# A change to a kernel

A Trainium2 kernel in Tile for eight cores. Each change is traced through the code before it is run; then its result is given, and at the end why.

## The inputs

From the reference program:

~~~python
D_MODEL = 1024
BATCH = 1
SEQ = 1024
DEPTH = 2
GRID_W = 64
CTX_LEN = 256
HEAD_DIM = 64
N_Q_HEADS = 16
N_KV_HEADS = 4
Q_PER_KV = N_Q_HEADS // N_KV_HEADS
D_ATTN = N_Q_HEADS * HEAD_DIM
D_KV = N_KV_HEADS * HEAD_DIM
D_LRU = D_MODEL
LRU_BLOCKS = 16
LRU_BLOCK = D_LRU // LRU_BLOCKS
CONV_W = 4
CONV_PAD_LEFT = 2
LRU_C = 8.0
ROPE_THETA = 10000.0
Q_BLOCK = 128
EPS = 1e-6
D_IN = 2 * D_ATTN + 2 * D_KV + 2 * D_LRU + 2 * D_MODEL
kernel_name = "hybrid_gqa_rglru_dit_trunk"
_drawn_inputs = setup_float32
def setup_float32(seed: int = 0) -> dict:
    key = jax.random.key(0)
    ks = jax.random.split(key, 20)
    def nrm(k, shape, s):
        return jax.random.normal(k, shape, jnp.float32) * s
    a0 = jax.random.uniform(ks[14], (DEPTH, 2, D_LRU), jnp.float32, minval=0.9, maxval=0.999)
    return {
        "x": nrm(ks[0], (BATCH, SEQ, D_MODEL), 1.0),
        "c": nrm(ks[1], (BATCH, D_MODEL), 1.0),
        "ctx": nrm(ks[2], (BATCH, CTX_LEN, D_MODEL), 1.0),
        "c_ctx": nrm(ks[3], (D_MODEL,), 1.0),
        "norm_g": 1.0 + nrm(ks[4], (DEPTH, D_MODEL), 0.05),
        "w_mod": nrm(ks[5], (DEPTH, D_MODEL, 3 * D_MODEL), 0.5 * D_MODEL ** -0.5),
        "b_mod": nrm(ks[6], (DEPTH, 3 * D_MODEL), 0.01),
        "w_in": nrm(ks[7], (DEPTH, D_MODEL, D_IN), D_MODEL ** -0.5),
        "q_norm_g": 1.0 + nrm(ks[8], (DEPTH, HEAD_DIM), 0.05),
        "k_norm_g": 1.0 + nrm(ks[9], (DEPTH, HEAD_DIM), 0.05),
        "conv_w": nrm(ks[10], (DEPTH, CONV_W, D_LRU), CONV_W ** -0.5),
        "conv_b": nrm(ks[11], (DEPTH, D_LRU), 0.01),
        "lru_gate_w": nrm(ks[12], (DEPTH, 2, 2, LRU_BLOCKS, LRU_BLOCK, LRU_BLOCK), LRU_BLOCK ** -0.5),
        "lru_gate_b": nrm(ks[13], (DEPTH, 2, 2, D_LRU), 0.01),
        "lru_lambda": jnp.log(a0) - jnp.log1p(-a0),
        "w_a_out": nrm(ks[15], (DEPTH, D_ATTN, D_MODEL), D_ATTN ** -0.5),
        "w_b_out": nrm(ks[16], (DEPTH, D_LRU, D_MODEL), D_LRU ** -0.5),
        "w_out": nrm(ks[17], (DEPTH, D_MODEL, D_MODEL), D_MODEL ** -0.5),
    }
def setup_float32(seed=0):
    import zlib
    import numpy as np
    out = dict(_drawn_inputs(seed))
    spreads = {}
    factors = {'ctx': 6.576,
     'c_ctx': 3.161,
     'norm_g': 3.872,
     'b_mod': 5.01,
     'q_norm_g': 8.0,
     'k_norm_g': 8.0,
     'conv_b': 8.0,
     'lru_gate_b': 8.0}
    for name, (base, spread) in spreads.items():
        noise = np.random.default_rng([zlib.crc32(name.encode()), seed]).standard_normal(out[name].shape)
        drawn = base * np.exp(spread * noise) if base else spread * noise
        out[name] = __import__('jax').numpy.asarray(drawn.astype(out[name].dtype))
    for name, factor in factors.items():
        out[name] = (out[name] * factor).astype(out[name].dtype)
    return out
def setup_inputs():
    return {k: jnp.asarray(v).astype(jnp.bfloat16) for k, v in setup_float32(0).items()}
~~~

## The kernel

This version passes the check below.

~~~python
import numpy as np
import concourse.bass as bass
from concourse import mybir
AF = mybir.ActivationFunctionType
OP = mybir.AluOpType
AX = mybir.AxisListType
F32 = mybir.dt.float32
F16 = mybir.dt.float16
BF = mybir.dt.bfloat16
I32 = mybir.dt.int32
G8 = [list(range(8))]
EPS = 1e-6
def input_shard_spec():
    ax = ("core_a", "core_b", "hbm")
    return {"x": (None, ax, None), "ctx": (None, ax, None)}
def _rope_tables():
    freqs = 10000.0 ** (-np.arange(16, dtype=np.float64) / 16)
    p = np.arange(128)
    tab = np.zeros((128, 8, 2, 32), np.float32)
    for t in range(8):
        rows = 2 * t + p // 64
        cols = p % 64
        ang = np.concatenate([rows[:, None] * freqs, cols[:, None] * freqs], 1)
        tab[:, t, 0] = np.cos(ang)
        tab[:, t, 1] = np.sin(ang)
    return tab.reshape(128, 512)
def kernel(tc, ins, outs):
    nc = tc.nc
    pid = nc.sync.partition_id()
    kvh = pid // 2
    V, S, P, T = nc.vector, nc.scalar, nc.gpsimd, nc.tensor
    def after(inst, dep):
        tc.add_manual_dep(
            inst.ins, dep.ins.name,
            mybir.DependencyInfo(mybir.DependencyClass.Sync, mybir.DependencyReason.DATA),
            reason="keep the exchange ahead of the bulk load",
        )
    id32_d = nc.inline_tensor(np.eye(128, dtype=np.float32), name="id32c")
    rope_d = nc.inline_tensor(_rope_tables(), name="ropec")
    from contextlib import ExitStack
    from itertools import islice
    with ExitStack() as st:
        sb = st.enter_context(tc.sbuf_pool(name="sb", bufs=1))
        sb3 = st.enter_context(tc.sbuf_pool(name="sb3", bufs=3))
        sb2 = st.enter_context(tc.sbuf_pool(name="sb2", bufs=2))
        ps_1 = st.enter_context(tc.psum_pool(name="ps_1", bufs=3))
        ps_2 = st.enter_context(tc.psum_pool(name="ps_2", bufs=2))
        ps_p = st.enter_context(tc.psum_pool(name="ps_p", bufs=3))
        ps_t = ps_1
        sbp = st.enter_context(tc.sbuf_pool(name="sbp", bufs=6))
        def wv(*streams):
            live = [[g, n, 0] for g, n in streams]
            while live:
                x = min(live, key=lambda e: (e[2] + 0.5) / e[1])
                x[2] += 1
                if next(x[0], x) is x:
                    live.remove(x)
                else:
                    yield
        def weave(*streams):
            for _ in wv(*streams):
                pass
        def pj():
            return ps_p.tile([128, 512], F32, name="pj", tag="pj")
        def s1t():
            return ps_1.tile([128, 512], F32, name="s1", tag="s1")
        def s2t():
            return ps_2.tile([128, 2, 256], F32, name="s2")
        csl = bass.ds(pid * 128, 128)
        prc = sb.tile([16, 128], BF, name="prc")
        pra = sb.tile([22, 128], BF, name="pra")
        prb = sb.tile([22, 128], BF, name="prb")
        id32 = sb.tile([128, 128], F32, name="id32")
        id16 = sb.tile([128, 128], F16, name="id16")
        idb = sb.tile([128, 128], BF, name="idb")
        xin = sb.tile([128, 1024], BF, name="xin", tag="zaA")
        cin = sb.tile([32, 1024], BF, name="cin", tag="zaB")
        wmod = [sb.tile([128, 8, 3, 128], BF, name=f"wmod{l}", tag="tr" if l == 0 else "a") for l in range(2)]
        rope = sb.tile([128, 8, 2, 32], F32, name="rope")
        gqk = sb.tile([128, 2, 2, 64], F32, name="gqk")
        gqkb = sb.tile([128, 2, 2, 64], BF, name="gqkb")
        def load_wmod(l):
            wm = ins["w_mod"][l].rearrange("(k p) c -> p k c", p=128)
            return [nc.sync.dma_start(out=wmod[l][:, :, t, :], in_=wm[:, :, bass.ds(pid * 128 + t * 1024, 128)]) for t in range(3)]
        warm = sb.tile([128, 1], F32, name="warm")
        V.memset(warm[:], 0.0)
        S.activation(warm[:], warm[:], AF.Tanh)
        nc.scalar.dma_start(out=xin[:], in_=ins["x"][0])
        load_wmod(0)
        nc.scalar.dma_start(out=id32[:], in_=id32_d[:, :])
        nc.scalar.dma_start(out=cin[:], in_=ins["ctx"][0])
        nc.scalar.dma_start(out=prc[0:8, :], in_=ins["c"][0].rearrange("(k p) -> k p", p=128))
        nc.scalar.dma_start(out=prc[8:16, :], in_=ins["c_ctx"].rearrange("(k p) -> k p", p=128))
        nc.sync.dma_start(out=pra[16:22, :], in_=ins["b_mod"].rearrange("l (t c) -> (l t) c", t=3)[:, csl])
        nc.sync.dma_start(out=pra[0:16, :], in_=ins["norm_g"].rearrange("l (k p) -> (l k) p", p=128))
        def load_cols(l, dep1=None, dep2=None):
            wi = ins["w_in"][l].rearrange("(k p) c -> p k c", p=128)
            wt = sb.tile([128, 8, 384], BF, name="wt")
            wu = sb.tile([128, 8, 256], BF, name="wu")
            def ld(dst, src, dep=None):
                i = nc.sync.dma_start(out=dst, in_=src)
                if dep is not None:
                    after(i, dep)
            ld(wt[:, :, 64:128], wi[:, :, bass.ds(kvh * 64 + 1024, 64)])
            ld(wt[:, :, 0:64], wi[:, :, bass.ds(kvh * 64 + 1280, 64)])
            def rest():
                ld(wt[:, :, 128:256], wi[:, :, bass.ds(pid * 128, 128)], dep1)
                ld(wt[:, :, 256:384], wi[:, :, bass.ds(pid * 128 + 1536, 128)], dep1)
            def rest2(dep2):
                ld(wu[:, :, 0:128], wi[:, :, bass.ds(pid * 128 + 2560, 128)], dep2)
                ld(wu[:, :, 128:256], wi[:, :, bass.ds(pid * 128 + 3584, 128)], dep2)
            if dep1 is None:
                rest()
                rest2(None)
            return wt, wu, rest, rest2
        def load_big(l, deps):
            wi = ins["w_in"][l].rearrange("(k p) c -> p k c", p=128)
            ws = []
            for src, dep in zip((wi[:, :, 4608:5632], wi[:, :, 5632:6656],
                        ins["w_b_out"][l].rearrange("(k p) c -> p k c", p=128),
                        ins["w_a_out"][l].rearrange("(k p) c -> p k c", p=128),
                        ins["w_out"][l].rearrange("(k p) c -> p k c", p=128)), deps):
                w = sb3.tile([128, 8, 1024], BF, name="big")
                after(nc.sync.dma_start(out=w[:], in_=src), dep)
                ws.append(w)
            return ws
        cols = load_cols(0, dep1=True)
        nc.sync.dma_start(out=prb[0:8, :], in_=ins["conv_w"].rearrange("l j c -> (l j) c")[:, csl])
        nc.sync.dma_start(out=prb[8:10, :], in_=ins["conv_b"][:, csl])
        nc.sync.dma_start(out=prb[10:18, :], in_=ins["lru_gate_b"].rearrange("l d g c -> (l d g) c")[:, csl])
        nc.sync.dma_start(out=prb[18:22, :], in_=ins["lru_lambda"].rearrange("l d c -> (l d) c")[:, csl])
        nc.sync.dma_start(out=rope[:], in_=rope_d[:, :].rearrange("p (t s f) -> p t s f", t=8, s=2))
        nc.sync.dma_start(out=gqkb[:, 0, :, :], in_=ins["k_norm_g"][:, :].partition_broadcast(128))
        nc.sync.dma_start(out=gqkb[:, 1, :, :], in_=ins["q_norm_g"][:, :].partition_broadcast(128))
        def newton(y, x, shape, tag):
            c = 0.703952253
            t = sb.tile(shape, F32, name=tag)
            V.tensor_scalar(out=t[:].bitcast(I32), in0=x.bitcast(I32), scalar1=1, scalar2=None, op0=OP.arith_shift_right)
            V.tensor_scalar(out=y.bitcast(I32), in0=t[:].bitcast(I32), scalar1=-1.0, scalar2=1595932665.0, op0=OP.mult, op1=OP.add)
            for m, a in ((-1.0, 2.38924456), (-0.5 * c * c * c, 1.5 * c)):
                V.tensor_tensor(out=t[:], in0=y, in1=y, op=OP.mult)
                V.scalar_tensor_tensor(out=t[:], in0=t[:], scalar=m, in1=x, op0=OP.mult, op1=OP.mult)
                V.scalar_tensor_tensor(out=y, in0=t[:], scalar=a, in1=y, op0=OP.add, op1=OP.mult)
        ones = sb.tile([128, 128], BF, name="ones")
        xT = sb.tile([128, 8, 160], F32, name="xT0")
        xsq = sb.tile([128, 8, 160], BF, name="xsq", tag="zsB")
        rb = sb.tile([128, 160], F32, name="rb")
        xv = sb.tile([128, 160], F32, name="xv")
        pa = sb.tile([128, 38], F32, name="pa")
        modall = [sb.tile([128, 8, 3, 2], F32, name=f"modall{l}") for l in range(2)]
        s4 = sb.tile([128, 8, 2, 2], F16, name="s4")
        Gm, Sh, Gt = [], [], []
        def rsqrt_norm(xsq):
            p = s1t()
            for k in range(8):
                T.matmul(p[:, 0:160], lhsT=ones[:], rhs=xsq[:, k, :], start=k == 0, stop=k == 7)
            V.tensor_scalar(out=xv[:], in0=p[:, 0:160], scalar1=1.0 / 1024, scalar2=EPS, op0=OP.mult, op1=OP.add)
            newton(rb[:], xv[:], [128, 160], "xnt")
        def times_rb(out, x):
            for eng, a, b in ((V, 0, 2), (P, 6, 8), (V, 2, 4), (V, 4, 6)):
                eng.tensor_tensor(out=out[:, a:b, :], in0=x[:, a:b, :], in1=rb[:].unsqueeze(1).to_broadcast([128, b - a, 160]), op=OP.mult)
        def mod_mm(l):
            mp = pj()
            for t in range(3):
                for k in range(8):
                    T.matmul(mp[:, t * 4:t * 4 + 4], lhsT=wmod[l][:, k, t, :], rhs=s4[:, k, :, :], start=k == 0, stop=k == 7)
            ms = sb.tile([128, 3, 2], F32, name=f"ms{l}")
            V.tensor_reduce(out=ms[:], in_=mp[:, 0:12].rearrange("p (t c h) -> p t c h", t=3, c=2), op=OP.add, axis=AX.X)
            V.tensor_tensor(out=ms[:], in0=ms[:], in1=pa[:, 32 + 3 * l:35 + 3 * l].unsqueeze(2).to_broadcast([128, 3, 2]), op=OP.add)
            return ms
        def mod_gather(l, ms):
            with tc.collective(replica_groups=G8, shared_outs=[modall[l][:]], sems=1) as cc:
                inc = cc.remote_dma_broadcast_einops(modall[l][:], ms[:], remote_sem=cc.sems[0], repeat="R p t c -> S p R t c")
                trig = cc.last_trigger
                cc.wait_inc(cc.sems[0], inc, acquire=[modall[l][:]])
            return trig
        def mod_use(l):
            g = sb.tile([128, 8, 2], F32, name=f"gm{l}")
            V.scalar_tensor_tensor(out=g[:], in0=modall[l][:, :, 1, :], scalar=1.0, in1=pa[:, 16 + 8 * l:24 + 8 * l].unsqueeze(2).to_broadcast([128, 8, 2]), op0=OP.add, op1=OP.mult)
            Gm.append(g)
            Sh.append(modall[l][:, :, 0, :])
        def mod_gate(l):
            gt = sb.tile([128, 8, 2], F32, name=f"gt{l}")
            V.tensor_scalar(out=gt[:], in0=modall[l][:, :, 2, :], scalar1=0.25, scalar2=None, op0=OP.mult)
            Gt.append(gt)
        def bc32(ap):
            return ap.unsqueeze(2).to_broadcast([128, 8, 32])
        def send_h(Hown):
            hall = sb.tile([128, 8, 8, 160], F16, name="hall", tag="hall")
            with tc.collective(replica_groups=G8, shared_outs=[hall[:]], sems=1) as cc:
                inc = cc.remote_dma_broadcast_einops(hall[:], Hown[:], remote_sem=cc.sems[0], repeat="R p k f -> S p R k f")
                trig = cc.last_trigger
                cc.wait_inc(cc.sems[0], inc, acquire=[hall[:]])
            return hall, trig
        ET = mybir.EngineType
        order = {ET.PE, ET.DVE, ET.Activation}
        with tc.manual_schedule(engines=order):
            V.memset(ones[:], 1.0)
            V.tensor_copy(idb[:], id32[:])
            xq = [ps_1.tile([128, 1024], BF, name="xq", tag="s1") for _ in range(2)]
            for k in range(8):
                T.transpose(xq[k // 4][:, (k % 4) * 128:(k % 4 + 1) * 128], xin[:, k * 128:(k + 1) * 128], idb[:])
            xqv = [x[:, 0:512].rearrange("p (k f) -> p k f", k=4) for x in xq]
            S.activation(xsq[:, 0:4, 0:128], xqv[0], AF.Square)
            V.tensor_copy(xT[:, 4:8, 0:128], xqv[1])
            S.activation(xsq[:, 4:8, 0:128], xqv[1], AF.Square)
            V.tensor_copy(xT[:, 0:4, 0:128], xqv[0])
            cq = ps_1.tile([128, 1024], BF, name="xq", tag="s1")
            for k in range(8):
                T.transpose(cq[:, k * 32:(k + 1) * 32], cin[:, k * 128:(k + 1) * 128], idb[0:32, 0:32])
            cqv = cq[:, 0:256].rearrange("p (k f) -> p k f", k=8)
            S.activation(xsq[:, :, 128:160], cqv, AF.Square)
            V.tensor_copy(xT[:, :, 128:160], cqv)
            pa_ps = ps_t.tile([128, 1024], BF, name="tp", tag="s1")
            T.transpose(pa_ps[:, 0:16], prc[:, :], idb[0:16, 0:16])
            V.tensor_copy(pa[:, 0:16], pa_ps[:, 0:16])
            ct = sb.tile([128, 16], F32, name="ct")
            S.activation(ct[:], pa[:, 0:16], AF.Tanh, scale=0.5)
            cs = sb.tile([128, 16], F32, name="cs")
            V.scalar_tensor_tensor(out=cs[:], in0=ct[:], scalar=1.0, in1=pa[:, 0:16], op0=OP.add, op1=OP.mult)
            V.tensor_scalar(out=cs[:], in0=cs[:], scalar1=0.5, scalar2=None, op0=OP.mult)
            csv = cs[:].rearrange("p (c k) -> p k c", c=2)
            V.tensor_copy(s4[:, :, :, 0], csv)
            V.tensor_tensor(out=s4[:, :, :, 1], in0=csv, in1=s4[:, :, :, 0], op=OP.subtract)
            rsqrt_norm(xsq)
            pa_ps = ps_t.tile([128, 1024], BF, name="tp", tag="s1")
            T.transpose(pa_ps[:, 0:22], pra[:, :], idb[0:22, 0:22])
            V.tensor_copy(pa[:, 16:38], pa_ps[:, 0:22])
            ms0 = mod_mm(0)
            xn = sb.tile([128, 8, 160], F32, name="xn", tag="m1")
            times_rb(xn, xT)
        mtrig = mod_gather(0, ms0)
        with tc.manual_schedule(engines=order):
            mod_use(0)
            h = sb.tile([128, 8, 160], F16, name="hown")
            for k in range(8):
                if k < 5:
                    h_last = V.tensor_scalar(out=h[:, k, 0:128], in0=xn[:, k, 0:128], scalar1=Gm[0][:, k, 0:1], scalar2=Sh[0][:, k, 0:1], op0=OP.mult, op1=OP.add)
                else:
                    S.activation(h[:, k, 0:128], xn[:, k, 0:128], AF.Identity, scale=Gm[0][:, k, 0:1], bias=Sh[0][:, k, 0:1])
            hc_t = sb.tile([128, 8, 32], F32, name="hc_t")
            P.tensor_tensor(out=hc_t[:], in0=xn[:, :, 128:160], in1=bc32(Gm[0][:, :, 1]), op=OP.mult)
            P.tensor_tensor(out=h[:, :, 128:160], in0=hc_t[:], in1=bc32(Sh[0][:, :, 1]), op=OP.add)
        hall, trig = send_h(h)
        V.tensor_copy(id16[:], id32[:])
        mod_gate(0)
        for dst, src in ((cols[0][:, :, 128:256], 0), (cols[0][:, :, 256:384], 1536)):
            after(nc.sync.dma_start(out=dst, in_=ins["w_in"][0].rearrange("(k p) c -> p k c", p=128)[:, :, bass.ds(pid * 128 + src, 128)]), trig)
        cols[3](trig)
        lg = sb.tile([128, 8, 128], BF, name="lg")
        V.memset(lg[:], 0.0)
        for b in range(2):
            after(nc.sync.dma_start(out=lg[b * 64:b * 64 + 64, :, b * 64:b * 64 + 64], in_=ins["lru_gate_w"].rearrange("l d g h i j -> h i (l d g) j")[bass.ds(pid * 2 + b, 1)][0]), trig)
        for i in load_wmod(1):
            after(i, trig)
        big = load_big(0, [trig] * 5)
        after(V.tensor_copy(gqk[:], gqkb[:]), h_last)
        V.tensor_scalar(out=gqk[:, 1, :, :], in0=gqk[:, 1, :, :], scalar1=0.125, scalar2=None, op0=OP.mult)
        def tables(l, eng, eng2, dep=None):
            def aft(i):
                if dep is not None:
                    after(i, dep)
            A = sb.tile([128, 9, 2, 64], F32, name="tabA")
            B = sb.tile([128, 8, 2, 64], F32, name="tabB")
            ng = sb.tile([128, 2, 64], F32, name="ng")
            aft(eng.tensor_scalar(out=ng[:], in0=gqk[:, :, l, :], scalar1=-1.0, scalar2=0.0, op0=OP.mult, op1=OP.add))
            aft(eng.tensor_copy(A[:, 8, :, :], gqk[:, :, l, :]))
            for w in range(2):
                g = gqk[:, w, l, :]
                for hf in range(2):
                    cc_ = rope[:, :, 0, hf * 16:hf * 16 + 16]
                    sn_ = rope[:, :, 1, hf * 16:hf * 16 + 16]
                    for s in range(2):
                        o = hf * 32 + s * 16
                        op_ = hf * 32 + (1 - s) * 16
                        gp = (ng[:, w, :] if s == 0 else g)[:, op_:op_ + 16]
                        aft(eng.tensor_tensor(out=A[:, 0:8, w, o:o + 16], in0=cc_, in1=g[:, o:o + 16].unsqueeze(1).to_broadcast([128, 8, 16]), op=OP.mult))
                        aft(eng2.tensor_tensor(out=B[:, :, w, o:o + 16], in0=sn_, in1=gp.unsqueeze(1).to_broadcast([128, 8, 16]), op=OP.mult))
            return A, B
        tab = tables(0, V, P)
        upad = sb.tile([128, 1286], F16, name="upad")
        for a, b in ((0, 2), (258, 261), (1285, 1286)):
            V.memset(upad[:, a:b], 0.0)
        V.memset(upad[:, 772:773], 0.0)
        vaug = sb.tile([128, 10, 65], F16, name="vaug")
        V.memset(vaug[:, :, 64:65], 1.0)
        kat = sb.tile([128, 10, 128], F16, name="kat")
        V.memset(kat[:, :, 127:128], 1.0)
        pb_ps = ps_t.tile([128, 1024], BF, name="tp", tag="s1")
        T.transpose(pb_ps[:, 0:22], prb[:, :], idb[0:22, 0:22])
        pb = sb.tile([128, 22], F32, name="pb")
        after(V.tensor_copy(pb[:], pb_ps[:, 0:22]), h_last)
        dconv = sb.tile([128, 8, 128], F16, name="dconv")
        for q in range(8):
            P.tensor_scalar(out=dconv[:, q, :], in0=id16[:], scalar1=pb[:, q:q + 1], scalar2=0.0, op0=OP.mult, op1=OP.add)
        lam = pb[:, 18:22]
        spa = sb.tile([128, 4], F32, name="spa")
        spb = sb.tile([128, 4], F32, name="spb")
        spc = sb.tile([128, 3, 4], F32, name="spc")
        S.activation(spa[:], lam, AF.Abs)
        S.activation(spa[:], spa[:], AF.Exp, scale=-1.0)
        S.activation(spa[:], spa[:], AF.Ln, bias=1.0)
        S.activation(warm[:], spa[:, 0:1], AF.Tanh)
        V.tensor_scalar(out=spb[:], in0=lam, scalar1=-1.0, scalar2=0.0, op0=OP.mult, op1=OP.max)
        V.tensor_tensor(out=spa[:], in0=spa[:], in1=spb[:], op=OP.add)
        V.tensor_scalar(out=spc[:, 0, :], in0=spa[:], scalar1=-4.0, scalar2=None, op0=OP.mult)
        V.tensor_scalar(out=spc[:, 1, :], in0=spa[:], scalar1=2.0, scalar2=None, op0=OP.mult)
        hgb = sb.tile([128, 8], F32, name="hgb")
        V.tensor_scalar(out=hgb[:], in0=pb[:, 10:18], scalar1=0.5, scalar2=None, op0=OP.mult)
        for l in range(2):
            last = l == 1
            tabA, tabB = tab
            wt, wu = cols[0], cols[1]
            wgA, wgB, wb, wa, wo = big
            n = 128 if last else 160
            i0 = 2 if last else 0
            hcx = sb.tile([128, 8, 256], F16, name="hcx", tag="w")
            V.tensor_copy(hcx[:].rearrange("p k (r f) -> p k r f", r=8), hall[:, :, :, 128:160].rearrange("p r k f -> p k r f"))
            def htile(i, k):
                return hall[:, i - 2, k, 0:128] if i >= 2 else hcx[:, k, i * 128:(i + 1) * 128]
            def hchunk(cn, k):
                return hcx[:, k, :] if cn == 0 else hall[:, 4 * (cn - 1):4 * cn, k, 0:128]
            ssk = sb.tile([128, 10], F32, name="ssk")
            kr = sb.tile([128, 10, 64], F32, name="kr")
            rvk = sb.tile([128, 10], F32, name="rvk")
            rk = sb.tile([128, 10], F32, name="rk")
            kaT = sb.tile([128, 1280], F16, name="kaT")
            def tpt():
                return ps_t.tile([128, 1024], F16, name="tp", tag="s1")
            def kvproj(tl):
                nt, i = len(tl), tl[0]
                p = s1t()
                pv = p[:].rearrange("p (t c) -> p t c", c=128)
                for t, ii in enumerate(tl):
                    for k in range(8):
                        T.matmul(pv[:, t, :], lhsT=htile(ii, k), rhs=wt[:, k, 0:128], start=k == 0, stop=k == 7)
                ks = pv[:, 0:nt, 64:128]
                sq = sb2.tile([128, 4, 64], F32, name="sqk")
                S.activation(sq[:, 0:nt, :], ks, AF.Square)
                V.tensor_reduce(out=ssk[:, i:i + nt], in_=sq[:, 0:nt, :], op=OP.add, axis=AX.X)
                V.tensor_scalar(out=rvk[:, i:i + nt], in0=ssk[:, i:i + nt], scalar1=1.0 / 64, scalar2=EPS, op0=OP.mult, op1=OP.add)
                newton(rk[:, i:i + nt], rvk[:, i:i + nt], [128, nt], f"rkt{i}")
                S.copy(vaug[:, i:i + nt, 0:64], pv[:, 0:nt, 0:64])
                if i < 2:
                    V.tensor_tensor(out=kr[:, 0:2, :], in0=ks, in1=tabA[:, 8, 0, :].unsqueeze(1).to_broadcast([128, 2, 64]), op=OP.mult)
                else:
                    t2 = sb2.tile([128, 4, 64], F32, name="t2")
                    V.tensor_tensor(out=kr[:, i:i + 4, :], in0=ks, in1=tabA[:, i - 2:i + 2, 0, :], op=OP.mult)
                    kv5 = ks.rearrange("p t (x s f) -> p t x s f", x=2, s=2)
                    tb5 = tabB[:, i - 2:i + 2, 0, :].rearrange("p t (x s f) -> p t x s f", x=2, s=2)
                    t5 = t2[:].rearrange("p t (x s f) -> p t x s f", x=2, s=2)
                    for s in range(2):
                        V.tensor_tensor(out=t5[:, :, :, s, :], in0=kv5[:, :, :, 1 - s, :], in1=tb5[:, :, :, s, :], op=OP.mult)
                    P.tensor_tensor(out=kr[:, i:i + 4, :], in0=kr[:, i:i + 4, :], in1=t2[:], op=OP.add)
                V.tensor_tensor(out=kr[:, i:i + nt, :], in0=kr[:, i:i + nt, :], in1=rk[:, i:i + nt].unsqueeze(2).to_broadcast([128, nt, 64]), op=OP.mult)
                P.tensor_copy(kat[:, i:i + nt, 0:64], kr[:, i:i + nt, :])
                V.tensor_tensor(out=kat[:, i:i + nt, 64:127], in0=kr[:, i:i + nt, 0:63], in1=kat[:, i:i + nt, 0:63], op=OP.subtract)
            def ktrans(tl):
                nt, i = len(tl), tl[0]
                tp = tpt()
                for t in range(nt):
                    T.transpose(tp[:, t * 128:(t + 1) * 128], kat[:, i + t, :], id16[:])
                S.copy(kaT[:, i * 128:(i + nt) * 128], tp[:, 0:nt * 128])
            ssq = sb.tile([128, 10, 2], F32, name="ssq")
            qr = sb.tile([128, 10, 2, 64], F32, name="qr", tag="m1")
            qat = sb.tile([128, 10, 2, 128], F16, name="qat")
            P.memset(qat[:, :, :, 127], 0.0)
            QF = {}
            sga = sb.tile([128, 10, 128], F16, name="sga")
            def qproj(i):
                p = pj()
                pv = p[:].rearrange("p (t c) -> p t c", c=256)
                for t in range(2):
                    for k in range(8):
                        T.matmul(pv[:, t, :], lhsT=htile(i + t, k), rhs=wt[:, k, 128:384], start=k == 0, stop=k == 7)
                    yield
                qs = pv[:, :, 0:128]
                sq = sb2.tile([128, 4, 64], F32, name="sqk")
                S.activation(sq[:].rearrange("p (t h) d -> p t (h d)", t=2), qs, AF.Square)
                V.tensor_reduce(out=ssq[:, i:i + 2, :], in_=sq[:].rearrange("p (t h) d -> p t h d", t=2), op=OP.add, axis=AX.X)
                q4 = qs.rearrange("p t (h d) -> p t h d", h=2)
                if i < 2:
                    for t in range(2):
                        V.tensor_tensor(out=qr[:, t, :, :], in0=q4[:, t, :, :], in1=tabA[:, 8, 1, :].unsqueeze(1).to_broadcast([128, 2, 64]), op=OP.mult)
                else:
                    t2 = sb2.tile([128, 4, 64], F32, name="t2")
                    for t in range(2):
                        ti = i - 2 + t
                        V.tensor_tensor(out=qr[:, i + t, :, :], in0=q4[:, t, :, :], in1=tabA[:, ti, 1, :].unsqueeze(1).to_broadcast([128, 2, 64]), op=OP.mult)
                        s6 = q4[:, t, :, :].rearrange("p h (x s f) -> p h x s f", x=2, s=2)
                        t6 = t2[:, 2 * t:2 * t + 2, :].rearrange("p h (x s f) -> p h x s f", x=2, s=2)
                        b6 = tabB[:, ti, 1, :].rearrange("p (x s f) -> p x s f", x=2, s=2)
                        for s in range(2):
                            V.tensor_tensor(out=t6[:, :, :, s, :], in0=s6[:, :, :, 1 - s, :], in1=b6[:, :, s, :].unsqueeze(1).to_broadcast([128, 2, 2, 16]), op=OP.mult)
                    P.tensor_tensor(out=qr[:, i:i + 2, :, :].rearrange("p t h d -> p (t h) d"), in0=qr[:, i:i + 2, :, :].rearrange("p t h d -> p (t h) d"), in1=t2[:], op=OP.add)
                S.activation(sga[:, i:i + 2, :], pv[:, :, 128:256], AF.Tanh, scale=0.5)
                V.scalar_tensor_tensor(out=sga[:, i:i + 2, :], in0=sga[:, i:i + 2, :], scalar=1.0, in1=pv[:, :, 128:256], op0=OP.add, op1=OP.mult)
                yield
            def qfinish(tl):
                a, b = tl[0], tl[-1] + 1
                m = b - a
                rv = sb.tile([128, 4, 2], F32, name="rvq")
                V.tensor_scalar(out=rv[:, 0:m, :], in0=ssq[:, a:b, :], scalar1=1.0 / 64, scalar2=EPS, op0=OP.mult, op1=OP.add)
                rq = sb.tile([128, 4, 2], F32, name="rq")
                newton(rq[:, 0:m, :], rv[:, 0:m, :], [128, m, 2], f"rqt{m}")
                V.tensor_tensor(out=qat[:, a:b, :, 0:64], in0=qr[:, a:b, :, :], in1=rq[:, 0:m, :].unsqueeze(3).to_broadcast([128, m, 2, 64]), op=OP.mult)
                V.tensor_copy(qat[:, a:b, :, 64:127], qat[:, a:b, :, 0:63])
                yield
                QF[tl[0]] = prep2(tl, S.copy if tl is g0 else V.tensor_copy)
                yield
            ztok = sb.tile([128, 10, 128], F16, name="ztok")
            nm = sb.tile([128, 10, 3, 2], F32, name="nm")
            def pass1(tiles, keych):
                grp = g2 if tiles[0] < 2 else (g0 if tiles[0] < 6 else g1)
                ng_ = len(grp)
                for i in tiles:
                    t = i - grp[0]
                    for cn, (k0, kn) in enumerate(keych):
                        for hd in range(2):
                            pr = s1t()
                            c = (hd * ng_ + t) * 128
                            T.matmul(pr[:, 0:kn], lhsT=QF[grp[0]][:, c:c + 128], rhs=kaT[:, k0:k0 + kn], start=True, stop=True)
                            V.tensor_reduce(out=nm[:, i, cn, hd:hd + 1], in_=pr[:, 0:kn], op=OP.max, axis=AX.X, negate=True)
                        yield
                a, b = tiles[0], tiles[-1] + 1
                V.tensor_reduce(out=qat[:, a:b, :, 127], in_=nm[:, a:b, 0:len(keych), :].rearrange("p i c h -> p i h c"), op=OP.min, axis=AX.X)
            def prep2(tiles, copy=V.tensor_copy, tag=None):
                nt = len(tiles)
                W = nt * 128
                qaT = sb.tile([128, 2 * W], F16, name=f"qaT_{tiles[0]}_{nt}", tag=tag or f"qaT{tiles[0]}_{nt}")
                tp = tpt()
                for hd in range(2):
                    for t, i in enumerate(tiles):
                        T.transpose(tp[:, (hd * nt + t) * 128:(hd * nt + t + 1) * 128], qat[:, i, hd, :], id16[:])
                QF["copy"] = copy(qaT[:], tp[:, 0:2 * W])
                return qaT[:]
            def fin2(tiles):
                nt = len(tiles)
                W = nt * 128
                tp = tpt()
                for t, i in enumerate(tiles):
                    T.transpose(tp[:, t * 128:(t + 1) * 128], ztok[:, i, :], id16[:])
                if tiles[0] >= 2:
                    V.tensor_copy(zsA[:, tiles[0] - 2:tiles[0] - 2 + nt, 0:128], tp[:, 0:W].rearrange("p (t f) -> p t f", f=128))
                else:
                    V.tensor_copy(zsA[:, :, 128:160], tp[:, 0:256].rearrange("p (r f) -> p r f", f=32))
            def pass2(tiles, nk, qf):
                nt = len(tiles)
                W = nt * 128
                step = 512 // W
                for hd in range(2):
                    ov = None
                    pend = []
                    def pv_():
                        j, pt = pend.pop(0)
                        for e in range(step):
                            for t in range(nt):
                                T.matmul(ov[:, t, :], lhsT=pt[:, e * W + t * 128:e * W + (t + 1) * 128], rhs=vaug[:, j + e, :], start=j + e + t == 0, stop=j + e == nk - 1, skip_group_check=True)
                    for j in range(0, nk, step):
                        s_ = s2t()[:].rearrange("p a f -> p (a f)")
                        for e in range(step):
                            T.matmul(s_[:, e * W:(e + 1) * W], lhsT=kaT[:, (j + e) * 128:(j + e + 1) * 128], rhs=qf[:, hd * W:(hd + 1) * W], start=True, stop=True)
                        pt = sbp.tile([128, 512], F16, name="pt")
                        S.activation(pt[:], s_, AF.Exp)
                        pend.append((j, pt))
                        if len(pend) > 2:
                            if ov is None:
                                ov = pj()[:, 0:260].rearrange("p (t d) -> p t d", d=65)
                            pv_()
                        yield
                    if ov is None:
                        ov = pj()[:, 0:260].rearrange("p (t d) -> p t d", d=65)
                    while pend:
                        pv_()
                    rec = sb2.tile([128, 4], F32, name="rec")
                    V.reciprocal(rec[:, 0:nt], ov[:, 0:nt, 64])
                    for t, i in enumerate(tiles):
                        V.scalar_tensor_tensor(out=ztok[:, i, hd * 64:hd * 64 + 64], in0=ov[:, t, 0:64], scalar=rec[:, t:t + 1], in1=sga[:, i, hd * 64:hd * 64 + 64], op0=OP.mult, op1=OP.mult)
            kch = [(0, 512), (512, 512), (1024, 256)]
            g0, g1, g2 = [2, 3, 4, 5], [6, 7, 8, 9], [0, 1]
            CH = [(0, 256), (256, 512), (768, 512)]
            UOFF = [2, 261, 773]
            uc = sb.tile([128, 1280], F16, name="uc")
            sgb = sb.tile([128, 1280], F16, name="sgb")
            c0 = 256 if last else 0
            def uproj(cn):
                t0, N = CH[cn]
                p = pj()
                for k in range(8):
                    T.matmul(p[:, 0:N], lhsT=wu[:, k, 0:128], rhs=hchunk(cn, k), start=k == 0, stop=k == 7)
                    if k == 3:
                        yield
                S.copy(upad[:, UOFF[cn]:UOFF[cn] + N], p[:, 0:N])
                yield
            def gbproj(cn):
                t0, N = CH[cn]
                p = pj()
                for k in range(8):
                    T.matmul(p[:, 0:N], lhsT=wu[:, k, 128:256], rhs=hchunk(cn, k), start=k == 0, stop=k == 7)
                    if k == 3:
                        yield
                S.activation(sgb[:, t0:t0 + N], p[:, 0:N], AF.Tanh, scale=0.5)
                V.scalar_tensor_tensor(out=sgb[:, t0:t0 + N], in0=sgb[:, t0:t0 + N], scalar=1.0, in1=p[:, 0:N], op0=OP.add, op1=OP.mult)
                yield
            def conv():
                for cn, (t0, N) in enumerate(CH):
                    p = pj()
                    for j in range(4):
                        o_ = UOFF[cn] - 2 + j
                        T.matmul(p[:, 0:N], lhsT=dconv[:, l * 4 + j, :], rhs=upad[:, o_:o_ + N], start=j == 0, stop=j == 3)
                    S.activation(uc[:, t0:t0 + N], p[:, 0:N], AF.Identity, bias=pb[:, 8 + l:9 + l])
                    yield
            L = {}
            def gates(d):
                if d == 0:
                    L["tr"] = sb.tile([128, 2, 1280], F32, name="tr")
                    L["ti"] = sb.tile([128, 2, 1280], F16, name="ti", tag="ti")
                    L["a"] = sb.tile([128, 2, 1280], F32, name="a", tag="a")
                tr, ti_, a_ = L["tr"], L["ti"], L["a"]
                c_ = l * 2 + d
                for g in range(2):
                    q = l * 4 + d * 2 + g
                    for cn, (t0, N) in enumerate(CH):
                        p = pj()
                        T.matmul(p[:, 0:N], lhsT=lg[:, q, :], rhs=uc[:, t0:t0 + N], start=True, stop=True)
                        S.activation((tr if g == 0 else ti_)[:, d, t0:t0 + N], p[:, 0:N], AF.Tanh, scale=0.5, bias=hgb[:, q:q + 1])
                        yield
                S.activation(a_[:, d, :], tr[:, d, :], AF.Exp, scale=spc[:, 0, c_:c_ + 1], bias=spc[:, 0, c_:c_ + 1])
                S.activation(tr[:, d, :], tr[:, d, :], AF.Tanh, scale=spc[:, 1, c_:c_ + 1], bias=spc[:, 1, c_:c_ + 1])
                P.tensor_scalar(out=ti_[:, d, :], in0=ti_[:, d, :], scalar1=1.0, scalar2=1.0, op0=OP.mult, op1=OP.add)
                P.tensor_tensor(out=ti_[:, d, :], in0=ti_[:, d, :], in1=uc[:], op=OP.mult)
                yield
            def lru_tail():
                tr, ti_, a_ = L["tr"], L["ti"], L["a"]
                w_ = sb.tile([128, 2, 1280], F16, name="w", tag="w")
                for d in range(2):
                    i = V.scalar_tensor_tensor(out=w_[:, d, :], in0=a_[:, d, :], scalar=1.0, in1=tr[:, d, :], op0=OP.add, op1=OP.mult)
                    after(i, qf1_copy)
                    yield
                    V.tensor_tensor(out=w_[:, d, :], in0=w_[:, d, :], in1=ti_[:, d, :], op=OP.mult)
                    if d == 0:
                        V.tensor_tensor_scan(w_[:, 0, :], a_[:, 0, :], w_[:, 0, :], 0.0, op0=OP.mult, op1=OP.add)
                        yield
                V.tensor_tensor_scan(w_[:, 1, 0:256][:, ::-1], a_[:, 1, 0:256][:, ::-1], w_[:, 1, 0:256][:, ::-1], 0.0, op0=OP.mult, op1=OP.add)
                V.tensor_copy(warm[:], w_[:, 1, 0:1])
                V.tensor_tensor_scan(w_[:, 1, 256:1280][:, ::-1], a_[:, 1, 256:1280][:, ::-1], w_[:, 1, 256:1280][:, ::-1], warm[:], op0=OP.mult, op1=OP.add)
                yield
                V.tensor_tensor(out=w_[:, 0, c0:], in0=w_[:, 0, c0:], in1=w_[:, 1, c0:], op=OP.add)
                if not last:
                    V.tensor_tensor(out=zsB[:, :, 128:160], in0=w_[:, 0, 0:256].rearrange("p (r f) -> p r f", r=8), in1=sgb[:, 0:256].rearrange("p (r f) -> p r f", r=8), op=OP.mult)
                V.tensor_tensor(out=zsB[:, :, 0:128], in0=w_[:, 0, 256:].rearrange("p (r f) -> p r f", r=8), in1=sgb[:, 256:].rearrange("p (r f) -> p r f", r=8), op=OP.mult)
                yield
            def a2a(dst, src):
                with tc.collective(replica_groups=G8, shared_outs=[dst[:]], sems=1) as cc:
                    inc = cc.remote_dma_broadcast_einops(dst[:], src[:], remote_sem=cc.sems[0], rearrange="R p S f -> S p R f")
                    trig = cc.last_trigger
                    cc.wait_inc(cc.sems[0], inc, acquire=[dst[:]])
                return trig
            def seq(*gens):
                for g in gens:
                    yield from g
            gmt = sb.tile([128, 16, 160], F16, name="gmt", tag="gmt")
            def gmerge():
                for c in range(0, 16, 2):
                    p = pj()
                    for e in range(2):
                        for k in range(8):
                            T.matmul(p[:, e * n:e * n + n], lhsT=(wgA if c < 8 else wgB)[:, k, (c % 8 + e) * 128:(c % 8 + e + 1) * 128], rhs=h[:, k, 0:n], start=k == 0, stop=k == 7)
                    S.activation(gmt[:, c:c + 2, 0:n], p[:, 0:2 * n].rearrange("p (e f) -> p e f", e=2), AF.Tanh, scale=0.5)
                    yield
            def run(*gens):
                for _ in seq(*gens):
                    pass
            if last:
                run(gmerge())
            with tc.manual_schedule(engines={ET.PE}):
                for tl in (g0, g1, g2):
                    kvproj(tl)
                run(qproj(2), qproj(4))
                qfg0 = qfinish(g0)
                next(qfg0)
                run(uproj(1), uproj(2))
                for tl in (g0, g1, g2):
                    ktrans(tl)
                run(uproj(0))
                if not last:
                    ms1 = mod_mm(1)
                run(qfg0)
                p1g0, p1g1 = pass1(g0, kch), pass1(g1, kch)
                gm = iter(()) if last else gmerge()
                qfg1 = qfinish(g1)
                weave((p1g0, 12), (seq(conv(), gates(0), qproj(6), qproj(8), islice(qfg1, 1), gates(1)), 24))
                S.activation(L["tr"][:], L["tr"][:], AF.Sqrt, scale=0.25)
                q0 = prep2(g0)
                run(qfg1)
                weave((islice(p1g1, 6), 6), (seq(gbproj(1), islice(gm, 3)), 2 if last else 5))
                p2g0 = pass2(g0, 10, q0)
                weave((islice(p2g0, 8), 8), (p1g1, 6), *([] if last else [(seq(qproj(0), islice(gm, 3)), 6)]))
                if not last:
                    qfg2 = qfinish(g2)
                    next(qfg2)
                q1 = prep2(g1)
                if not last:
                    run(islice(gm, 1), qfg2, islice(p2g0, 2), pass1(g2, [(0, 256)]), islice(p2g0, 2), islice(gm, 1))
                    qc = prep2(g2)
                qf1_copy = QF["copy"]
                zsA = sb.tile([128, 8, n], F16, name="zsA", tag="zsA")
                zsB = sb.tile([128, 8, n], F16, name="zsB", tag="zsB")
                zaA = sb.tile([128, 8, n], F16, name="zaA", tag="zaA")
                zaB = sb.tile([128, 8, n], F16, name="zaB", tag="zaB")
                weave((islice(p2g0, 5), 5), (seq(gbproj(2), *([] if last else [gbproj(0)])), 2 if last else 4))
                weave((p2g0, 7 if last else 3), (lru_tail(), 6))
                fin2(g0)
            if not last:
                mod_gather(1, ms1)
                mod_use(1)
                mod_gate(1)
            a2a(zaB, zsB)
            m1 = sb.tile([128, 8, 160], F16, name="m1h", tag="uc")
            mT = sb.tile([128, 8, 160], F16, name="mT", tag="mT")
            grp = [(0, 4), (4, 8)] if last else [(0, 3), (3, 6), (6, 8)]
            def mmul(w, src, c, d):
                p = pj()
                pv = p[:, 0:(d - c) * n].rearrange("p (c f) -> p c f", f=n)
                for e in range(c, d):
                    for k in range(8):
                        T.matmul(pv[:, e - c, :], lhsT=w[:, k, e * 128:(e + 1) * 128], rhs=src[:, k, 0:n], start=k == 0, stop=k == 7)
                return pv
            def yb():
                for c, d in grp:
                    pv = mmul(wb, zaB, c, d)
                    V.scalar_tensor_tensor(out=m1[:, c:d, 0:n], in0=gmt[:, 8 + c:8 + d, 0:n], scalar=1.0, in1=pv, op0=OP.add, op1=OP.mult)
                    yield
            with tc.manual_schedule(engines={ET.PE}):
                side = []
                if not last:
                    def ctx_attn():
                        yield from pass2(g2, 2, qc)
                        fin2(g2)
                    side = [(seq(ctx_attn(), gm), 7)]
                p2g1 = pass2(g1, 10, q1)
                weave((islice(p2g1, 10), 10), *side)
                weave((p2g1, 10), (yb(), 3))
                fin2(g1)
            ztrig = a2a(zaA, zsA)
            if not last:
                tab = tables(1, P, P, ztrig)
            for c, d in grp:
                pv = mmul(wa, zaA, c, d)
                m2 = sb2.tile([128, 4, 128], F16, name="m2")
                m2v = m2[:].rearrange("p a f -> p (a f)")[:, 0:(d - c) * n].rearrange("p (c f) -> p c f", f=n)
                V.scalar_tensor_tensor(out=m2v, in0=gmt[:, c:d, 0:n], scalar=1.0, in1=pv, op0=OP.add, op1=OP.mult)
                V.tensor_tensor(out=mT[:, c:d, 0:n], in0=m1[:, c:d, 0:n], in1=m2v, op=OP.add)
            if not last:
                xsq = sb.tile([128, 8, 160], BF, name="xsq", tag="zsB")
                xn = sb.tile([128, 8, 160], F32, name="xn", tag="m1")
                for c, d in grp:
                    pv = mmul(wo, mT, c, d)
                    for e in range(c, d):
                        for u, v, q in ((0, 128, 0), (128, 160, 1)):
                            V.scalar_tensor_tensor(out=xT[:, e, u:v], in0=pv[:, e - c, u:v], scalar=Gt[0][:, e, q:q + 1], in1=xT[:, e, u:v], op0=OP.mult, op1=OP.add)
                    S.activation(xsq[:, c:d, :], xT[:, c:d, :], AF.Square)
                    for u, v, q in ((0, 128, 0), (128, 160, 1)):
                        P.tensor_tensor(out=xn[:, c:d, u:v], in0=xT[:, c:d, u:v], in1=Gm[1][:, c:d, q].unsqueeze(2).to_broadcast([128, d - c, v - u]), op=OP.mult)
                cols = load_cols(1)
                rsqrt_norm(xsq)
                times_rb(xn, xn)
                h = sb.tile([128, 8, 160], F16, name="hown")
                P.tensor_tensor(out=h[:, :, 128:160], in0=xn[:, :, 128:160], in1=bc32(Sh[1][:, :, 1]), op=OP.add)
                for k in range(8):
                    if k in (2, 4, 6, 7):
                        S.activation(h[:, k, 0:128], xn[:, k, 0:128], AF.Identity, bias=Sh[1][:, k, 0:1])
                    else:
                        V.tensor_scalar(out=h[:, k, 0:128], in0=xn[:, k, 0:128], scalar1=Sh[1][:, k, 0:1], scalar2=None, op0=OP.add)
                hall, trig = send_h(h)
                big = load_big(1, [ztrig, ztrig, trig, trig, trig])
            else:
                oown = sb.tile([128, 1024], BF, name="oown", tag="ztok")
                oall = sb.tile([128, 2, 8, 512], BF, name="oall", tag="hall")
                xg = sb.tile([128, 2, 1024], F32, name="xg", tag="a")
                for b in range(2):
                    p = pj()
                    p2 = pj()
                    for e in range(4):
                        k = b * 4 + e
                        T.transpose(p[:, e * 128:(e + 1) * 128], xT[:, k, 0:128], id32[:])
                        T.matmul(p2[:, e * 128:(e + 1) * 128], lhsT=Gt[1][:, k, 0:1].to_broadcast([128, 128]), rhs=id32[:], start=True, stop=True)
                    S.copy(xg[:, 0, b * 512:(b + 1) * 512], p[:])
                    S.copy(xg[:, 1, b * 512:(b + 1) * 512], p2[:])
                for b in range(2):
                    p = pj()
                    for k in range(8):
                        T.matmul(p[:], lhsT=mT[:, k, 0:128], rhs=wo[:, k, b * 512:(b + 1) * 512], start=k == 0, stop=k == 7)
                    tmp = sb.tile([128, 512], F32, name="otmp", tag="qat")
                    V.tensor_tensor(out=tmp[:], in0=p[:], in1=xg[:, 1, b * 512:(b + 1) * 512], op=OP.mult)
                    V.tensor_tensor(out=oown[:, b * 512:(b + 1) * 512], in0=tmp[:], in1=xg[:, 0, b * 512:(b + 1) * 512], op=OP.add)
                    with tc.collective(replica_groups=G8, shared_outs=[oall[:, b, :, :]], sems=1) as cc:
                        inc = cc.remote_dma_broadcast_einops(oall[:, b, :, :], oown[:, b * 512:(b + 1) * 512], remote_sem=cc.sems[0], repeat="R p f -> S p R f")
                        cc.wait_inc(cc.sems[0], inc, acquire=[oall[:, b, :, :]])
                    (nc.sync if b == 0 else nc.scalar).dma_start(out=outs[0][0].rearrange("(r p) c -> p r c", p=128)[:, :, b * 512:(b + 1) * 512], in_=oall[:, b, :, :])
~~~

## The check

Each version is built for the chip and then run in the instruction-level simulator with its race detector on. The run must end, and the outputs must be finite and agree with the reference within bounds. A version can fail by a data race, a semaphore race, a deadlock, NaN or inf, wrong values, a read of memory that it has not written, or a refusal by the build. The simulator fills memory that was never written with NaN and refuses most reads of bytes that still belong to an earlier tile. Tile gives a tile its slot at its first write; tiles of one tag take their slots in the order in which the code first writes them, while other ready work may be reordered; a deadlock over slots is found when the kernel is built.

## Change 1, to the kernel above

~~~diff
--- before.py
+++ after.py
@@ -144,8 +144,8 @@
         ones = sb.tile([128, 128], BF, name="ones")
         xT = sb.tile([128, 8, 160], F32, name="xT0")
         xsq = sb.tile([128, 8, 160], BF, name="xsq", tag="zsB")
-        rb = sb.tile([128, 160], F32, name="rb")
-        xv = sb.tile([128, 160], F32, name="xv")
+        rb = sb.tile([128, 160], F32, name="rb", tag="sga")
+        xv = sb.tile([128, 160], F32, name="xv", tag="kaT")
         pa = sb.tile([128, 38], F32, name="pa")
         modall = [sb.tile([128, 8, 3, 2], F32, name=f"modall{l}") for l in range(2)]
         s4 = sb.tile([128, 8, 2, 2], F16, name="s4")
@@ -532,10 +532,9 @@
                 yield
             def lru_tail():
                 tr, ti_, a_ = L["tr"], L["ti"], L["a"]
-                w_ = sb.tile([128, 2, 1280], F16, name="w", tag="w")
+                w_ = sb.tile([128, 2, 1280], F16, name="w", tag="wl")
                 for d in range(2):
                     i = V.scalar_tensor_tensor(out=w_[:, d, :], in0=a_[:, d, :], scalar=1.0, in1=tr[:, d, :], op0=OP.add, op1=OP.mult)
-                    after(i, qf1_copy)
                     yield
                     V.tensor_tensor(out=w_[:, d, :], in0=w_[:, d, :], in1=ti_[:, d, :], op=OP.mult)
                     if d == 0:
@@ -640,9 +639,10 @@
                     side = [(seq(ctx_attn(), gm), 7)]
                 p2g1 = pass2(g1, 10, q1)
                 weave((islice(p2g1, 10), 10), *side)
-                weave((p2g1, 10), (yb(), 3))
+                run(p2g1)
                 fin2(g1)
             ztrig = a2a(zaA, zsA)
+            run(yb())
             if not last:
                 tab = tables(1, P, P, ztrig)
             for c, d in grp:
~~~

### Trace

1. Hunks in order.
   - `rb` moves from its own tag to tag `sga`, and `xv` from its own tag to `kaT`. Both are [128,160] F32, 640 B, in pool `sb` with bufs=1.
   - `w_` moves from tag `w` (shared with `hcx`) to a new tag `wl`.
   - `after(i, qf1_copy)` is removed from `lru_tail`.
   - `weave((p2g1, 10), (yb(), 3))` becomes `run(p2g1)`, and `run(yb())` comes after `ztrig = a2a(zaA, zsA)`, outside the PE manual schedule. It touches `m1` (tag `uc`), `zaB`, `gmt` and PSUM tag `pj`.

2. Space, in bytes per partition. Slots of 5 KiB or more:
   - `big` 49152, `hall` 20480, `tr` 10240, `a` 10240, `wt` 6144, `pt` 6144.
   - `ti`, `w`, `m1`, `xT0`, `qat`, `gmt` at 5120 each make 30720.
   - Running sum: 133120.

   Middle slots:
   - `zsA`, `zsB`, `zaA`, `zaB`, `kr`, `kaT`, `sga`, `ztok`, `kat`, `uc`, `sgb`, `mT`, `hown` at 2560 make 33280.
   - `tabA`/`tabB`/`ng` 9216, `wu` 4096, `upad` and `vaug` 3904, the three `qaT` 5120, `dconv` and `lg` 4096, `rope`/`gqk`/`gqkb` 3584.
   - `sb2` 6144, identities, `ones` and parameter rows 2048, `hc_t` 1024, `rb`/`xv`/`xnt` 1920, small tiles about 2176.
   - Total before: about 209728.

   The change adds 5120 for `wl`, lowers `w` from 5120 to 4096, and drops 1280. That gives about 212544 against 212992 (the Trainium skill's SBUF page: about 208 KiB usable). It fits, narrowly; the limit is stated as approximate.

3. Do `rb` and `xv` fit in their new slots? `sga` is 10·128·2 = 2560 B, and so is `kaT`; 640 B is smaller. Shapes and dtypes belong to the tile, so no operand changes.

4. Who uses `rb` and `xv`, and when? Each tile is created once, before `for l in range(2)`. The first use is in the preamble: `rsqrt_norm(xsq)` writes `xv`, `newton(rb[:], xv[:], ...)` writes `rb`, and `times_rb(xn, xT)` reads it. The second use is at the end of trip l=0, under `if not last:`: `rsqrt_norm(xsq)` and `times_rb(xn, xn)`. The closure holds the same two tile objects, while `xsq` and `xn` are re-created there. So the lifetimes of `rb` and `xv` reach to the end of layer 0.

5. Who takes those slots between the two uses? In trip l=0, `sga = sb.tile(...)` with default tag `sga` is first written in `qproj(2)` by `S.activation(sga[:, i:i + 2, :], ..., AF.Tanh, scale=0.5)`. `kaT` is first written in `ktrans(g0)` by `S.copy(kaT[:, i * 128:...], ...)`. Each tag has one slot. Slots are granted at first write, in code order: `rb` then `sga`, `xv` then `kaT`.

6. Can `rb` be released before `sga` is written? A tile's release depends on all its accessors, and these include the late `rsqrt_norm` and `times_rb`. Following the late use backwards: `rsqrt_norm` reads `xsq`, squared from `xT`, which was updated from `mmul(wo, mT, ...)`. `mT` needs `zaA`, the exchange of `zsA`, filled by `fin2` from `ztok`. `ztok` is written by `scalar_tensor_tensor` with `in1=sga[...]`. So the late `rb` access needs `sga` written, and `sga` needs `rb` released. That is a cycle.

7. Same test for `xv` against `kaT`: pass 1 and pass 2 read `kaT`, their result reaches `ztok`, then `mT`, `xT`, `xsq`, then the late `V.tensor_scalar(out=xv[:], ...)`. It is a second cycle of the same form. No reordering breaks either, since every edge is data or slot ownership.

8. `w_` under `wl`: layer 0's tile is last read for `zsB` in `lru_tail`, before layer 1's `w_` is written, so bufs=1 serves. `hcx` under `w` is read by layer 0 projections and rewritten after the next `hall`. No cycle there.

9. Removed edge: `after(i, qf1_copy)` linked the first product to a `qaT` copy that it does not read. `a_` and `tr` keep their tracked dependences from `gates` and the Sqrt.

10. Moved `yb`: the first weave runs `gm` to its end, so `gmt` is complete; `zaB` was acquired by its exchange; `m1` under `uc` follows the last reads of `uc` in `gates`. `m1` is written before its read in the `wa` loop.

11. Weighing: space is tight but adds up; `w_`, the removed edge and `yb` hold. The slot cycles on `sga` and `kaT` are certain on every schedule and appear while the build allocates slots, before any simulation. The forecast is a deadlock over slots.

Verdict before the run: it deadlocks (chance of passing: 3 in 100).

### Result

The version deadlocked.

~~~text
concourse.bass_interp.DeadlockException: Deadlock detected!
Tile qat_2007 (needed by I-2008, InstMemset from kernel.py::367) is waiting for a slot of tag 'qat' (without tag= or offset=, a tile's tag is its name) of pool 'sb' (bufs=1); all of that tag's slots are held by qat_376.
Tile sga_378 (needed by I-559, InstActivation from kernel.py::396) is waiting for a slot of tag 'sga' (without tag= or offset=, a tile's tag is its name) of pool 'sb' (bufs=1); all of that tag's slots are held by rb_157.
Tile kaT_373 (needed by I-630, InstTensorCopy from kernel.py::363) is waiting for a slot of tag 'kaT' (without tag= or offset=, a tile's tag is its name) of pool 'sb' (bufs=1); all of that tag's slots are held by xv_158.
Tile tp_680 (needed by I-681, InstMatmult from kernel.py::434) is waiting for a slot of tag 's1' of pool 'ps_1' (bufs=3); all of that tag's slots are held by tp_625, tp_631, tp_637.
Tile big_305 (needed by I-306, InstDMACopy from kernel.py::124) is waiting for a slot of tag 'big' (without tag= or offset=, a tile's tag is its name) of pool 'sb3' (bufs=3); all of that tag's slots are held by big_299, big_301, big_303.
Tile wt_1942 (needed by I-1944, InstDMACopy from kernel.py::101) is waiting for a slot of tag 'wt' (without tag= or offset=, a tile's tag is its name) of pool 'sb' (bufs=1); all of that tag's slots are held by wt_143.
If the tiles on a line above must be live at the same time, raise bufs= for their tag or give some of them another tag.
Core 0, ins I-308, InstDMACopy from kernel.py::124 deadlocked waiting for instruction I-306, InstDMACopy from kernel.py::124 to start in instruction I-308
Core 0, ins I-560, InstTensorScalarPtr from kernel.py::397 deadlocked waiting for instruction I-559, InstActivation from kernel.py::396 to complete in instruction I-560
Core 0, ins I-590, InstTensorScalarPtr from kernel.py::397 deadlocked waiting for instruction I-589, InstActivation from kernel.py::396 to complete in instruction I-590
[cut]
~~~

## Trying a fix

Steps 4 to 7 found this fault. The lines for `sga_378`, held by `rb_157`, and `kaT_373`, held by `xv_158`, are its two cycles. A repair can end those early lifetimes before layer 0; private tags alone would bring step 2's 212544 to 213824, above 212992.

~~~diff
--- before.py
+++ after.py
@@ -663,4 +663,6 @@
                     for u, v, q in ((0, 128, 0), (128, 160, 1)):
                         P.tensor_tensor(out=xn[:, c:d, u:v], in0=xT[:, c:d, u:v], in1=Gm[1][:, c:d, q].unsqueeze(2).to_broadcast([128, d - c, v - u]), op=OP.mult)
+                rb = sb.tile([128, 160], F32, name="rb", tag="sga")
+                xv = sb.tile([128, 160], F32, name="xv", tag="kaT")
                 cols = load_cols(1)
                 rsqrt_norm(xsq)
~~~

The helpers read `rb` and `xv` from the enclosing function, so the late calls use the new tiles. Each slot passes from preamble tile to layer 0, to the late tile, to layer 1; the late writes follow the last reads of `sga` and `kaT` through `ztok`, `mT` and `xT`. No space is added. The risks are the narrow total of 212544 bytes and a fault in the moved `yb` that the deadlock hid; both look small. Chance of passing: 88 in 100.

The patched version passed the check.

The run confirms that the patched version builds, fits and ends with right values in the simulator; it was not run on a chip. The patch cures the fault and gives up no part of the change. It adds no wait that data did not impose: the late tiles follow layer 0's attention by data, and layer 1's `sga` and `kaT` follow the exchange of `h`. It does not prove the other hunks one by one, nor the byte total.

## Why change 1 failed

The rule is that a tile's release depends on all its accessors, wherever they stand in the program. It comes from the way Tile generates releases, and pool `sb` with bufs=1 has one slot per tag. Before the change `rb` and `xv` had tags of their own, so a lifetime that ran through the whole of layer 0 held back no other tile.

On a chip. The build stops while the instructions are being ordered, so no program exists and nothing reaches a chip.

The trace in hindsight. Steps 4 to 7 decided it. The sums of step 2 recount correctly, 209728 and then 212544, with small tiles taken as about 2176, an estimate. The patched version keeps `tag="wl"`, the removed edge and the moved `yb`, so the conclusions of steps 8 to 10 are borne out together in the simulator. Step 10 gives a wrong reason for `gmt`: in layer 0 the slices of 3, 3, 1 and 1 had already run all eight pieces of `gmerge`, and layer 1 ran it at the top of the trip, so the first weave of the attention for `g1` writes none of `gmt`. That `gmt` is complete by then is true.

To carry over. When a tile is put on another tile's tag in a bufs=1 pool, find the tile's last use anywhere in the program, including closures called again at the end of a loop trip. If the tile is written before the tag's other tile and that use depends on the other tile, the slots form a cycle; a fresh tile for the late use breaks it when no data has to survive between the two uses and the late write follows the last reads of the other tile.
